# A change to a kernel

A Trainium2 kernel in raw Bass. Each change is traced through the code before it is run; then its result is given, and at the end why.

## The inputs

From the reference program:

~~~python
D_MODEL = 1024
BATCH = 1
SEQ = 256
DEPTH = 2
LRU_WIDTH = D_MODEL // 2
LRU_BLOCKS = 8
LRU_BLOCK = LRU_WIDTH // LRU_BLOCKS
CONV_WIDTH = 4
LRU_C = 8.0
RET_HEADS = 8
RET_DIM = 64
RET_WIDTH = RET_HEADS * RET_DIM
RET_CHUNK = 128
RET_THETA = 10000.0
AB_IN = 2 * LRU_WIDTH + 4 * RET_WIDTH
AB_OUT = LRU_WIDTH + RET_WIDTH
NSA_HEADS = 16
NSA_KV_GROUPS = 4
NSA_HEAD_DIM = 64
NSA_REP = NSA_HEADS // NSA_KV_GROUPS
KV_WIDTH = NSA_KV_GROUPS * NSA_HEAD_DIM
CMP_LEN = 32
CMP_STRIDE = 16
SLC_LEN = 64
SLC_TOPK = 16
WINDOW = 512
NSA_QBLOCK = 32
ROPE_THETA = 500000.0
ROT_DIM = NSA_HEAD_DIM // 4
NSA_IN = NSA_HEADS * NSA_HEAD_DIM + 6 * KV_WIDTH + 3 * NSA_HEADS
FFN_HIDDEN = ((8 * D_MODEL // 3 + 255) // 256) * 256
EPS = 1e-6
NEG = -1e30
BIG = 1e30
N_EVEN = (DEPTH + 1) // 2
N_ODD = DEPTH // 2
GRID_W = 64
CTX_LEN = 256
HEAD_DIM = 64
BRANCH_W = 256
N_BRANCH = 4
A_Q_HEADS = 4
A_KV_HEADS = 2
D_Q_HEADS = 4
D_KV_HEADS = 2
FNET_GROUPS = 4
SGU_GROUPS = 4
GROUP_W = 64
def setup_inputs(seed=0):
    out = dict(first_inputs(seed))
    for name, value in second_inputs(seed + 1).items():
        if name != "x":
            out[name + "_2"] = value
    return out
def setup_inputs(seed=0):
    import zlib
    import numpy as np
    out = dict(_drawn_inputs(seed))
    spreads = {}
    factors = {'attn_norm': 4.966,
     'conv_b': 2.922,
     'gate_a_b': 8.0,
     'gate_x_b': 8.0,
     'cmp_pe_k': 8.0,
     'cmp_pe_v': 32.118,
     'ffn_norm': 5.9,
     'final_norm': 5.69,
     'ctx_2': 4.615,
     'norm_w_2': 8.0,
     'b_ada_2': 3.622,
     'qn_a_2': 8.0,
     'kn_a_2': 8.0,
     'qn_d_2': 8.0,
     'kn_d_2': 8.0,
     'sink_d_2': 8.0,
     'b_sp_2': 8.0,
     'b_merge_2': 8.0}
    for name, (base, spread) in spreads.items():
        noise = np.random.default_rng([zlib.crc32(name.encode()), seed]).standard_normal(out[name].shape)
        drawn = base * np.exp(spread * noise) if base else spread * noise
        out[name] = jnp.asarray(drawn.astype(out[name].dtype))
    for name, factor in factors.items():
        out[name] = (out[name] * factor).astype(out[name].dtype)
    return out
~~~

## The kernel

This version passes the check below. Parts that the changes do not touch are left out, as marked.

~~~python
import numpy as np
import concourse.bass as bass
from concourse import mybir
from contextlib import ExitStack
F32 = mybir.dt.float32
F32R = mybir.dt.float32r
BF16 = mybir.dt.bfloat16
ALU = mybir.AluOpType
ACT = mybir.ActivationFunctionType
AX = mybir.AxisListType
EPS = 1e-6
NSLOT = 3
SLOT = 2048
# ... lines 14 to 19 left out
class Signal:
    def __init__(self, sem):
        self.sem, self.n, self.value = sem, 0, {}
    def tick(self, name=None):
        self.n += 1
        if name is not None:
            self.value[name] = self.n
        return self.sem, 1
    def mark(self, name):
        self.value[name] = self.n
    def now(self):
        return self.sem, self.n
    def of(self, name):
        return self.sem, self.value[name]
class Counting(Signal):
    def of(self, name):
        return self.sem, self.value.get(name, 1)
class Banks:
    def __init__(self, psum):
        self.psum, self.place, self.empty = psum, {}, {}
        self.restart()
    def restart(self):
        self.next, self.holds, self.turns = 0, [None] * 8, {}
# ... lines 43 to 59 left out
    def emptied(self, name, signal):
        self.empty.setdefault(name, {})[signal.sem] = signal.n
# ... lines 62 to 81 left out
def build(nc, A, out):
    ctx = ExitStack()
    with ctx:
# ... lines 85 to 94 left out
        ring = sb("ring", NSLOT * SLOT)
# ... lines 96 to 98 left out
        XX = sb("XX", 8192, F32R)[:, :].rearrange("p (s k n) -> p s k n", s=2, k=8)
        XH, XL = XX[:, 0], XX[:, 1]
# ... lines 101 to 113 left out
        psum = ctx.enter_context(nc.psum_tensor("psum", [128, 4096], F32))
# ... lines 115 to 135 left out
        ident = C("ident")
# ... lines 137 to 164 left out
        def quarter(j):
            src, raw, hi, lo, _ = half(j // 2)
            return [v[:, j % 2 * 512:j % 2 * 512 + 512] for v in (src, raw, hi, lo)]
        def load(e, m):
            src, raw, _, _, j = half(m)
# ... lines 170 to 175 left out
        def high(e, m):
            _, raw, hi, _, j = half(m)
# ... lines 178 to 181 left out
        def low(e, m):
            _, raw, hi, lo, _ = half(m)
# ... lines 184 to 217 left out
        def ring_take(e, rings, cols, shape, **dims):
            n, i = rings.n, rings.n % NSLOT
            rings.n += 1
            e.wait_ge(s_slot[i], 16 * (n // NSLOT + 1))
            return ring[:, i * SLOT:i * SLOT + cols].rearrange(shape, **dims), n
        def tile(e, name, n=1, among=None):
            ap, gone = banks.take(name, n, among)
            for s, v in gone:
                e.wait_ge(s, v)
            return ap
# ... lines 228 to 246 left out
        def features2(e, dst, w, c, name, x=None, xs=NOW):
            for k in range(8):
                if x:
                    x(k)
                last = product2(e, dst, w, k, slice(c, c + 128), XX[:, :, k, xs], k == 0, k == 7)
            last.then_inc(*pe.tick(name))
        def features(e, dst, w, c, name, x=None, xs=NOW, parts=(XH, XL)):
            for k in range(8):
                if x:
                    x(k)
                last = product(e, dst, w, k, slice(c, c + 128), parts[0][:, k, xs], parts[1][:, k, xs], k == 0, k == 7)
            last.then_inc(*pe.tick(name))
        def rows(e, dst, w, t, cols, name, x=None, base=0):
            xs = slice(base + t * 128, base + t * 128 + 128)
            for k in range(8):
                if x:
                    x(k)
                last = product(e, dst, w, k, cols, XH[:, k, xs], XL[:, k, xs], k == 0, k == 7, turned=True)
# ... lines 265 to 328 left out
        def adapted_vector(e, p, src, gain, shift, inv, t, xs, hold=None):
# ... lines 330 to 347 left out
        def run(*work):
            work = list(work)
            while work:
                work = [g for g in work if next(g, g) is not g]
# ... lines 352 to 386 left out
        def parts_scalar(e, p, src, ready, ks=range(8)):
# ... lines 388 to 396 left out
        def residual_tensor(e, flow, p, name, made, c0=0):
# ... lines 398 to 405 left out
        def residual_vector(e, flow, p, q, begun=None):
# ... lines 407 to 447 left out
        def hybrid_tensor(e, flow, rings):
# ... lines 449 to 456 left out
            def values(j):
# ... lines 458 to 462 left out
            def score(t):
                b = tile(e, f"h.score{t}", 2)
                for j in range(2):
                    for p in range(2):
                        r = slice(64 * p, 64 * p + 64)
                        last = e.matmul(b[:, p * 512 + 256 * j:p * 512 + 256 + 128 * j], H.kk[r, t, 128 * j:128 * j + 128],
                                        H.qq[r, t, 128 * j:256], start=True, stop=True)
                last.then_inc(*pe.tick(f"h.score{t}"))
            def retained(t):
# ... lines 472 to 476 left out
                for jt in range(2):
                    for p in range(2):
                        vc = (2 * t + p) * 64
                        last = e.matmul(b[p * 64:p * 64 + 64, 128 * jt:256], H.vv[:, jt, vc:vc + 64],
# ... lines 481 to 487 left out
            def variance(j):
                b = tile(e, f"h.var{j}")
                e.wait_ge(*ac.of(f"h.rsq{j}"))
                for n in range(2):
                    for a in range(2):
                        c = 4 * n + 2 * a
                        last = e.matmul(b[:, c:c + 2], H.sq[:, 2 * j + a, n * 128:(n + 1) * 128], C("bones2", 0, 2), start=True,
                                        stop=True)
                last.then_inc(*pe.tick(f"h.var{j}"))
            def inverse(j):
                b = tile(e, f"h.inv{j}")
                e.wait_ge(*ve.of(f"h.rx{j}"))
                for a in range(2):
                    for n in range(2):
                        last = e.transpose(pairs(f"h.inv{j}")[:, a, n * 128:(n + 1) * 128],
# ... lines 503 to 581 left out
        def hybrid_vector(e, flow):
# ... lines 583 to 588 left out
            for j in range(4):
# ... lines 590 to 592 left out
                _, raw, hi, lo = quarter(j)
# ... lines 594 to 629 left out
            def rotated(p, dst, raw):
                for j in range(2):
                    swapped_vector(e, f"{p}{j}", raw[:, 2 * j:2 * j + 2, :], 2, H.sin, p)
                for j in range(2):
# ... lines 634 to 636 left out
                    e.tensor_tensor(v, v, raw[:, 2 * j:2 * j + 2, :], ALU.add).then_inc(*ve.tick(f"{p}.roped"))
# ... lines 638 to 649 left out
            def centred(j):
                e.wait_ge(*pe.of(f"h.mean{j}"))
                r = H.ro[:, 2 * j:2 * j + 2, :]
                e.scalar_tensor_tensor(out=r, in0=pairs(f"h.mean{j}"), scalar=-1.0, in1=r, op0=ALU.mult,
                                       op1=ALU.add).then_inc(*ve.tick(f"h.centred{j}"))
                banks.emptied(f"h.mean{j}", ve)
            def variance(j):
                e.wait_ge(*pe.of(f"h.var{j}"))
                e.tensor_scalar(H.ms[:, j, :], banks[f"h.var{j}"][:, 0:8], EPS, None, ALU.add).then_inc(*ve.tick(f"h.var{j}"))
# ... lines 659 to 713 left out
            e.scalar_tensor_tensor(out=H.uu, in0=H.uu, scalar=1.0, in1=H.gr, op0=ALU.add, op1=ALU.mult).then_inc(
# ... lines 715 to 730 left out
            for t in range(4):
                e.tensor_tensor_scan(H.conv[:, t, :], H.aa[:, t, :], H.uu[:, t, :], 0.0, ALU.mult, ALU.add).then_inc(
# ... lines 733 to 752 left out
        def hybrid_scalar(e, flow):
            e.dma_start(par[:, :], A["params"]).then_inc(s_const[1], 16)
# ... lines 755 to 758 left out
            for j in range(4):
# ... lines 760 to 763 left out
                _, raw, hi, _ = quarter(j)
                e.activation(hi, raw, ACT.Copy).then_inc(*ac.tick(f"hn.high{j}"))
                if j == 0:
                    e.dma_start(con[:, 0:first], A["consts"][:, 0:first]).then_inc(s_const[2], 16)
# ... lines 768 to 773 left out
            e.dma_start(con[:, first:cut], A["consts"][:, first:cut]).then_inc(s_const[4], 16)
            high_next(e, flow)
            high_next(e, flow)
            e.dma_start(con[:, cut:CN], A["consts"][:, cut:CN]).then_inc(s_const[3], 16)
            inverse_scalar(e, "hn")
            def raw(i, j):
                name = f"h.{'qk'[i]}{j}"
                e.wait_ge(*pe.of(name))
                e.activation(H.raw[i][:, 2 * j:2 * j + 2, :], pairs(name), ACT.Copy).then_inc(*ac.tick(name))
# ... lines 783 to 785 left out
            def out(t):
                e.wait_ge(*pe.of(f"h.ret{t}"))
                e.activation(H.ro[:, t, :], banks[f"h.ret{t}"][:, 0:256], ACT.Copy).then_inc(*ac.tick(f"h.ro{t}"))
# ... lines 789 to 796 left out
            for t in range(4):
                e.wait_ge(*ve.of(f"h.xr{t // 2}"))
                e.activation(H.conv[:, t, :], H.xr[:, t, 0:256], ACT.Identity, scale=P("conv_w", t * 4),
                             bias=P("conv_b", t)).then_inc(*ac.tick(f"h.tap{t}"))
# ... lines 801 to 812 left out
            for j in range(2):
                for g, dst, bias in ((0, H.gr, "ga_b"), (1, H.gi, "gx_b")):
                    e.wait_ge(*pe.of(f"h.gate{g}{j}"))
                    for h in range(2):
                        e.activation(dst[:, 2 * j + h, :], banks[f"h.gate{g}{j}"][:, h * 256:(h + 1) * 256], ACT.Sigmoid,
                                     bias=P(bias, 2 * j + h)).then_inc(*ac.tick(f"h.gate{g}{j}"))
# ... lines 819 to 867 left out
        def hybrid_sync(e, flow, rings):
            xT = A["xT"].rearrange("p (k n) -> p k n", k=8)
            ms = list(flow.ahead())
            for j in range(4):
                e.dma_start(X[:, 2 * j:2 * j + 2, NOW], xT[:, 2 * j:2 * j + 2, :]).then_inc(s_x[j], 16)
                src, raw, _, _ = quarter(j)
                e.dma_start(raw, src).then_inc(s_quarter[j], 16)
# ... lines 875 to 920 left out
        def ffn_vector(e, flow, l, q, beside):
# ... lines 922 to 929 left out
            for c in range(11):
# ... lines 931 to 940 left out
                e.tensor_tensor(F.sg[c % 3], halves(f"{p}.w1.{c}", 0), F.bb[c % 2], ALU.add).then_inc(*ve.tick())
# ... lines 942 to 948 left out
                e.tensor_tensor(F.hh[c % 3], halves(f"{p}.w3.{c}", 0), F.bb[2 + c % 2], ALU.add).then_inc(*ve.tick())
# ... lines 950 to 953 left out
            for m in range(8):
# ... lines 955 to 959 left out
                e.tensor_tensor(X[:, m, NOW], banks[f"{p}.w2.{m}"][:, 0:256], X[:, m, NOW], ALU.add).then_inc(*ve.tick())
                e.wait_ge(*ve.now())
                e.tensor_tensor(X[:, m, NOW], banks[f"{p}.w2.{m}"][:, 256:512], X[:, m, NOW], ALU.add).then_inc(
# ... lines 963 to 968 left out
        def ffn_scalar(e, flow, l, q, beside):
            p = f"f{l}"
            def high(c):
                e.wait_ge(*ve.of(f"{p}.hh.{c}"))
                for k in (2 * c, 2 * c + 1):
                    e.activation(hidden(k)[:, 0, :], F.hh[c % 3][:, k % 2, :], ACT.Copy).then_inc(*ac.tick(f"{p}.yh{k}"))
            def second(n, c):
# ... lines 976 to 978 left out
                e.activation(F.bb[2 * (n == "w3") + c % 2], halves(f"{p}.{n}.{c}", 1), ACT.Copy).then_inc(
                    *ac.tick(f"{p}.{n}.{c}"))
            for c in range(11):
# ... lines 982 to 992 left out
                if l + c == 0:
                    e.activation(identM, ident, ACT.Copy).then_inc(*ac.tick())
                    e.activation(MK[:, 128:416], C("masks"), ACT.Copy).then_inc(*ac.tick("masks"))
                    e.wait_ge(*gp.of("m.zero"))
                    e.activation(M.c[:, :, 0:2], P("cvec", 0, 16).rearrange("p (k v) -> p k v", v=2), ACT.Silu).then_inc(
# ... lines 998 to 1014 left out
        def ffn_gpsimd(e, l, beside):
            p = f"f{l}"
            rms_gpsimd(e, p)
            if l == 0:
                e.wait_ge(*ve.of("h.end"))
                e.wait_ge(*gp.now())
                e.memset(M.c, 0.0).then_inc(*gp.tick("m.zero"))
# ... lines 1022 to 1028 left out
        def ffn_sync(e, flow, l, ahead=()):
            ahead = iter(ahead)
            for c in range(22 + 11):
# ... lines 1032 to 1034 left out
                if l == 0 and c == 8:
                    e.wait_ge(*ve.of("h.end"))
                    e.dma_start(X[:, :, CTX], A["ctxT"].rearrange("p (k n) -> p k n", k=8)).then_inc(s_const[5], 16)
# ... lines 1038 to 1045 left out
        def probs(S, n, u):
            return S[n % 3][:, 0:u.heads * u.J].rearrange("p (q h j) -> p q h j", q=2, h=u.hh)
# ... lines 1048 to 1050 left out
        def scores_tensor(e, p, n, u, query, key):
            v = scored(p, n, u)
            for h in range(u.hh):
                for q in range(2):
                    r = slice(64 * q, 64 * q + 64)
                    t = e.matmul(v[:, q, h, :], query(h)[r], key[r], start=h == 0 or u.mask is None, stop=u.mask is None)
            if u.mask is not None:
                w = u.mask.shape[-1]
                for q in range(2):
                    t = e.matmul(v[:, q, :, u.at:u.at + w], identM, spread(u.mask, u.hh, w), start=False, stop=True)
# ... lines 1061 to 1067 stand in the diff
                b = tile(e, f"{p}.turn{n}", 2 if u.nj * u.heads > 4 else 1, (4,))
                e.wait_ge(*ve.of(f"{p}.scaled{n}"))
                for jt in range(u.nj):
                    for i in range(u.heads):
                        c = (jt * u.heads + i) * 128
                        t = e.transpose(b[0:u.kp, c:c + 128], s[:, i // u.hh, i % u.hh, jt * 128:jt * 128 + u.kp], ident)
                t.then_inc(*pe.tick(f"{p}.turn{n}"))
            scores(0)
            for n in range(N + 3):
                if n + 1 < N:
                    scores(n + 1)
                if n >= 3:
                    values(n - 3, T[(n - 3) % NT])
                for _ in range(steps[n]):
                    next(beside, None)
                if N - 1 <= n <= N and last:
# ... lines 1084 to 1092 stand in the diff
                u = units[n]
                nm, se = small(n, 0, u), small(n, 2, u)
                e.wait_ge(*pe.of(f"{p}.score{n}"))
                e.tensor_reduce(nm, scored(p, n, u), AX.X, ALU.max, negate=True).then_inc(*ve.tick())
# ... lines 1097 to 1101 left out
                if u.sink is not None:
# ... lines 1103 to 1105 left out
                    e.tensor_tensor(se, u.sink[0], nm, ALU.add).then_inc(*ve.tick(f"{p}.max{n}"))
            def scale(n):
# ... lines 1108 to 1110 left out
                if u.sink is not None:
                    e.tensor_tensor(sm, sm, se, ALU.add).then_inc(*ve.tick())
# ... lines 1113 to 1136 left out
        def turned(e, signal, p, n, u, T, a, z):
            e.wait_ge(*pe.of(f"{p}.turn{n}"))
            if n >= len(T):
                e.wait_ge(*pe.of(f"{p}.value{n - len(T)}"))
            dst, src = T[n % len(T)][0:u.kp, a:z], banks[f"{p}.turn{n}"][0:u.kp, a:z]
            if signal is ve:
                e.tensor_copy(dst, src).then_inc(*ve.tick(f"{p}.turned{n}"))
                banks.emptied(f"{p}.turn{n}", ve)
            else:
                e.activation(dst, src, ACT.Copy).then_inc(*ac.tick(f"{p}.turned{n}"))
                banks.emptied(f"{p}.turn{n}", ac)
        def attend_scalar(e, p, units, S, T, beside, steps, share, done=lambda n: None):
# ... lines 1149 to 1163 left out
            for n in range(N + 3):
                if n < N:
                    exps(n)
                if n < N:
                    for _ in range(steps[n]):
                        next(beside, None)
                if n >= 3:
                    done(n - 3)
                if 1 <= n <= N:
                    u = units[n - 1]
                    w = u.nj * u.heads * 128
                    turned(e, ac, p, n - 1, u, T, 0, min(w, 512) if share else w)
                if n >= N:
                    for _ in range(steps[n]):
                        next(beside, None)
            run(beside)
        M = Box()
# ... lines 1181 to 1211 stand in the diff
                    e.wait_ge(*pe.of(f"m.v{u}"))
                    e.tensor_tensor(to, banks[f"m.v{u}"][:, 0:256].rearrange("p (j g v) -> p j g v", j=2, g=4)[:, :, :, 0:2],
                                    bias, ALU.add).then_inc(*ve.tick())
                    banks.emptied(f"m.v{u}", ve)
                    if u % 3 == 2:
                        nw = P("norm_w2", 8 * l, 8).rearrange("p (m a) -> p m a", a=1).to_broadcast([128, 8, 2])
                        e.wait_ge(*ve.now())
                        e.scalar_tensor_tensor(out=MODS[l][:, 8:16, :], in0=MODS[l][:, 8:16, :], scalar=1.0, in1=nw,
# ... lines 1220 to 1226 stand in the diff
                    if u > 1:
                        e.wait_ge(*pe.of(f"m.v{u - 2}"))
                    e.activation(M.buf[u % 2], banks[f"m.{u}"][:, 0:256], ACT.Copy).then_inc(*ac.tick(f"m.{u}"))
                    banks.emptied(f"m.{u}", ac)
                yield
        N = Box()
        N.q, N.tmp = view(0, 2048, **eight), view(2048, 2048, **eight)
        N.kc, N.vc = [view(4096 + 512 * n, 512, **two) for n in range(2)]
        N.bufk, N.bufv = [view(5120 + 960 * n, 960, "p (l n) -> p l n", l=16) for n in range(2)]
        N.vs, N.vw = [view(7040 + 512 * n, 512, "p (t c) -> p t c", t=2) for n in range(2)]
        N.ks, N.kw = [view(8064 + 512 * n, 512, **two) for n in range(2)]
        N.gk, N.gv = view(10112, 60), view(10172, 60)
        N.kcT, N.kct = [view(10232 + 32 * n, 32, **two) for n in range(2)]
        N.vcs = view(10322, 256, "p (g d) -> p g d", g=4)
        N.Tc = view(10578, 512)
        N.gt = view(11090, 96, "p (t c) -> p t c", t=2)
        N.pe2 = view(11186, 64)
        N.S = [view(11250 + 1024 * n, 1024) for n in range(3)]
        N.w2 = view(14340, 128, "p (a c) -> p a c", a=2)
        N.T = [N.Tc] + [view(4096 + 1024 * n, 1024) for n in range(2)]
        N.units, N.at = [], []
        N.last = (14, 17, 20, 23)
        def nsa_part(v, n):
            it, t2, f, _ = N.at[n]
            return v[:, 4 * t2 + 2 * f:4 * t2 + 2 * f + 2, it * 128:it * 128 + 128]
        def nsa_value(n):
            it, t2, f, _ = N.at[n]
            return banks[f"n.value{it}{t2}{f}"][:, 0:256].rearrange("p (h n) -> p h n", h=2)
        N.part, N.value = nsa_part, nsa_value
# ... lines 1256 to 1267 left out
        def nsa_tensor(e, flow, rings):
# ... lines 1269 to 1294 left out
            for t in range(2):
                i = e.transpose(b[:, t * 64:t * 64 + 64], N.tmp[0:64, 0, t * 128:t * 128 + 128], ident[0:64, 0:64])
            i.then_inc(*pe.tick("n.turned.gates"))
            fm(8, "n.kw")
            tm(7, "n.vs")
            tm(9, "n.vw")
# ... lines 1301 to 1314 stand in the diff
            b = tile(e, "n.kcT")
            e.wait_ge(*ac.of("n.cv"))
            for p in range(2):
                g3 = N.gk.rearrange("p (a q n) -> p q a n", a=2, q=2)[:, p]
                t = e.matmul(b[p * 64:p * 64 + 64, 0:30], w2[:, 0, :], g3, start=True, stop=True)
            t.then_inc(*pe.tick("n.kcT"))
            b = tile(e, "n.vcs")
            for g in range(4):
                t = e.matmul(b[0:15, g * 64:g * 64 + 64], N.gv[:, g * 15:g * 15 + 15], w2[:, 1, :], start=True, stop=True)
# ... lines 1324 to 1332 stand in the diff
                    e.wait_ge(*ve.of("nkc.roped"))
                    e.wait_ge(*gp.of("nkw.roped"))
                    e.wait_ge(*ac.of("masks"))
# ... lines 1336 to 1338 left out
                scores_tensor(e, "n", n, N.units[n], lambda h: N.q[:, t2 * 4 + 2 * f + h, it * 128:it * 128 + 128],
                              (N.kcT, N.ks, N.kw)[br][:, t2, 0:N.units[n].J])
            held = {}
            def values(n, T):
# ... lines 1343 to 1351 left out
                for jt in range(N.units[n].nj):
                    for q in range(2):
                        g = 2 * t2 + q
                        v = N.vcs[:, g, :] if br == 0 else (N.vs, N.vw)[br - 1][:, jt, g * 64:g * 64 + 64]
                        t = e.matmul(b[64 * q:64 * q + 64, 0:256], v, T[:, jt * 512 + q * 256:jt * 512 + q * 256 + 256],
# ... lines 1357 to 1359 left out
            def begin(j, ks):
# ... lines 1361 to 1363 left out
                for k in ks:
                    e.wait_ge(*ve.of(f"n.x{N.last[k // 2]}"))
                    t = product(e, held["b"][:, j * 512:j * 512 + 256], w, k, slice(j * 128, j * 128 + 128), XH[:, k, NOW],
                                XL[:, k, NOW], k == 0, k == 7)
                return t
# ... lines 1369 to 1375 stand in the diff
            held["out"].done()
            residual_tensor(e, flow, "n", "nsa_out", None, 1)
            pe.mark("n.end")
        def nsa_vector(e, flow):
            def blocks():
                e.wait_ge(s_pe2, 48)
                for src, dst, what in ((N.kc, N.bufk, 0), (N.vc, N.bufv, 1)):
                    for g in range(4):
                        r = slice((g % 2) * 64, (g % 2) * 64 + 64)
                        for a in range(2):
                            for lh in range(2):
                                sv = src[r, g // 2, lh * 16:lh * 16 + 240].rearrange("p (n l a) -> p a l n", l=8, a=2)
# ... lines 1388 to 1390 left out
                                e.tensor_tensor(dst[a * 64:a * 64 + 64, lh * 8:lh * 8 + 8, g * 15:g * 15 + 15], sv[:, a],
                                                pv.to_broadcast([64, 8, 15]), ALU.add).then_inc(*ve.tick("n.blocks"))
# ... lines 1393 to 1451 left out
            e.tensor_tensor(kc, kc, N.kct[:, :, 0:15], ALU.add).then_inc(*ve.tick("nkc.roped"))
# ... lines 1453 to 1459 left out
            beside = modulation_vector(e)
            for _ in range(2):
                next(beside)
            beside = later(beside)
# ... lines 1464 to 1473 left out
        def nsa_scalar(e, flow):
            e.wait_ge(*pe.of("f0.end"))
            e.dma_start(N.pe2[0:64, :], A["pe"]).then_inc(s_pe2, 16)
            e.dma_start(N.pe2[64:128, :], A["pe"]).then_inc(s_pe2, 16)
            e.dma_start(view(14340, 128), A["cmp_w2"]).then_inc(s_pe2, 16)
# ... lines 1479 to 1511 left out
            beside = modulation_scalar(e)
            for _ in range(2):
                next(beside)
            def done(n):
                if N.at[n][3] == 2:
                    e.wait_ge(*pe.of(f"n.value{n}"))
                    e.activation(N.part(XH, n), N.value(n), ACT.Copy).then_inc(*ac.tick(f"n.xh{n}"))
            attend_scalar(e, "n", N.units, N.S, N.T, beside, evenly(24, 24), True, done)
            residual_scalar(e, flow, "n", "f1", ((ve, 23),))
            ac.mark("n.end")
        def nsa_gpsimd(e):
# ... lines 1523 to 1527 left out
            swapped_gpsimd(e, "nkw", N.kw, N.tmp[:, 2:4, :], 2, C("ncos"), "nkw")
            for c in range(4):
                t = slice(2 * c, 2 * c + 2)
# ... lines 1531 to 1543 stand in the diff
        def gain2(l, v):
            return lambda k: MODS[l][:, 8 + k, v:v + 1]
        def shift2(l, v):
            return lambda k: MODS[l][:, k, v:v + 1]
        SHIFT = MODS[1][:, 0:8, 0:1].to_broadcast([128, 8, 2])
        def context_tensor(e):
            rms = rms_tensor(e, "n01", SQC, lambda k: e.wait_ge(*ac.of(f"n01.sq{k}")))
            yield
            for _ in range(3):
# ... lines 1553 to 1612 left out
        def final_vector(e, flow):
# ... lines 1614 to 1619 left out
            e.tensor_scalar(B.m[:, 0:2], b[:, 0:2], EPS, None, ALU.add).then_inc(*ve.tick())
# ... lines 1621 to 1626 left out
            e.tensor_scalar(B.m[:, 2:4], B.u, EPS, None, ALU.add).then_inc(*ve.tick("fn.mean"))
# ... lines 1628 to 1643 left out
        def final_scalar(e, flow):
            e.wait_ge(*pe.of("fn.sums1"))
            e.activation(B.wide[1], banks["fn.sums1"][:, 0:256], ACT.Copy).then_inc(*ac.tick("fn.part1"))
# ... lines 1647 to 1653 left out
        WS, WQ = SM[:, 520:524], SM[:, 524:528]
# ... lines 1655 to 1666 left out
        def late_scalar(e, L, br):
            p = f"k{L.l}{br}"
            e.wait_ge(*ve.of(f"{p}.late"))
            for a in range(2):
                q = L.R[br][:, a, 0:256]
                e.activation(L.S3[br][:, a, 0:256], q, ACT.Square, bias=WS[:, 2 * br + a:2 * br + a + 1]).then_inc(
                    *ac.tick(f"{p}.sq"))
                e.wait_ge(*ac.now())
                e.activation(q, q, ACT.Identity, scale=P("qkn", L.l * 4 + br * 2),
                             bias=WQ[:, 2 * br + a:2 * br + a + 1]).then_inc(*ac.tick(f"{p}.raw"))
# ... lines 1677 to 1697 left out
        def between_scalar(e, flow, L):
            high_next(e, flow)
            e.wait_ge(*pe.of("n10.inv"))
            e.activation(wide("n10"), banks["n10.inv"][:, 0:256], ACT.Copy).then_inc(*ac.tick("n10.inv"))
# ... lines 1702 to 1761 left out
        MERGED = (0, 3, 2, 1)
        def merge_chunks(n):
            return range(max(1, -(-20 * n // 16)), -(-20 * (n + 1) // 16))
        def keys_tensor(e, flow, L):
            if L.l == 0:
# ... lines 1767 to 1769 left out
                inverse_tensor(e, L, 0)
                outer_tensor(e, flow, L, *OUTER[1])
                inverse_tensor(e, L, 1)
                outer_tensor(e, flow, L, 8, 2)
                rest_tensor(e, flow, L)
            else:
                early_tensor(e, flow, L)
                for c, r in OUTER:
                    outer_tensor(e, flow, L, c, r)
# ... lines 1779 to 1786 stand in the diff
            for br, c in enumerate(QUERIES):
                w = Chunk(flow, f"in_{L.l}", c)
                for a in range(2):
                    b = tile(e, f"k{L.l}{br}.q{a}")
                    for k in range(8):
                        if br + a == 0:
                            e.wait_ge(*ve.of(f"early.x{k}"))
                        for norm in steps.get((br, a, k), ()):
# ... lines 1795 to 1827 left out
        def context_keys_tensor(e, flow, L, norm):
# ... lines 1829 to 1839 left out
            def values(j):
# ... lines 1841 to 1868 left out
        def sums_scalar(e, L, br):
            p, v = f"k{L.l}{br}", sums(L, br)
            e.wait_ge(*pe.of(f"{p}.sums"))
            e.activation(v, banks[f"{p}.sums"][0:v.shape[0], 0:L.NT], ACT.Copy).then_inc(*ac.tick(f"{p}.sums"))
# ... lines 1873 to 1897 left out
        def inverse_tensor(e, L, br):
            p = f"k{L.l}{br}"
            b = tile(e, f"{p}.inv")
            e.wait_ge(*ve.of(f"{p}.rx"))
            for n in range(4):
                t = e.transpose(b[:, n * 128:(n + 1) * 128], L.RX[br][:, n, :, :].rearrange("p h d -> p (h d)"), ident)
            t.then_inc(*pe.tick(f"{p}.inv"))
# ... lines 1905 to 1920 left out
        def squares_vector(e, L, br):
# ... lines 1922 to 1926 left out
            e.tensor_scalar(ms[:, 0:8].rearrange("p (f t h) -> p t f h", f=f, h=2), v[:, :, 2:2 + f, 0:2], EPS, None,
                            ALU.add).then_inc(*ve.tick(f"{p}.kvar"))
            e.tensor_scalar(ms[:, 8:z].rearrange("p (t a h) -> p t a h", a=2, h=2), v[:, :, 0:2, 0:2], 64.0, 64 * EPS,
                            ALU.mult, ALU.add).then_inc(*ve.tick(f"{p}.qvar"))
            banks.emptied(f"{p}.var", ve)
            swapped_vector(e, p, L.T3[br], 3, C("asin"), f"k{br}", L.l + 1)
            if br == 1:
# ... lines 1934 to 1937 left out
                for raw, tmp, _ in parts:
                    e.tensor_tensor(raw, raw, tmp, ALU.add).then_inc(*ve.tick(f"{p}.roped"))
# ... lines 1940 to 1950 left out
        def keys_scalar(e, flow, L):
            l, NT = L.l, L.NT
            def raw(br, a, name, n):
# ... lines 1954 to 1956 left out
                e.activation(L.R[br][:, a, 0:n], v, ACT.Copy, scale=P("qkn", l * 4 + br * 2 + a // 2)).then_inc(
# ... lines 1958 to 2005 left out
        def outer_tensor(e, flow, L, c, r, beside=None):
            l, NT = L.l, L.NT
            w = Chunk(flow, f"in_{l}", c)
            for a in range(2):
                b = tile(e, f"l{l}.o{r}{a}")
                def x(k):
                    if l == 1 and r + a == 0:
                        e.wait_ge(*ve.of(f"n{l}0.x{k}"))
                    if beside:
                        next(beside[a], None)
                features(e, b[:, 0:NT], w, a * 128, f"l{l}.o{r}{a}", x, L.xs())
# ... lines 2017 to 2029 stand in the diff
                low_next(e, flow)
            inverse_vector(e, L, 0)
            low_next(e, flow)
# ... lines 2033 to 2128 left out
        def inner_vector(e, flow, L):
            l, NT = L.l, L.NT
            for r in (3, 2):
                for a in range(2):
# ... lines 2133 to 2135 left out
                    e.scalar_tensor_tensor(out=L.Z[:, r, a, :], in0=L.Z[:, r, a, :], scalar=1.0,
                                           in1=banks[f"l{l}.z{r}{a}"][:, 0:NT], op0=ALU.add, op1=ALU.mult).then_inc(
# ... lines 2138 to 2153 left out
            for v in range(NT // 256):
# ... lines 2155 to 2165 left out
                e.tensor_tensor(y[:, :, 1:128], even[:, :, 1:128], odd, ALU.add).then_inc(*ve.tick())
# ... lines 2167 to 2179 left out
        def branch_high(e, L, i):
            if i == 0:
                e.wait_ge(*ve.of(f"a{L.l}.finished{len(L.units) // 2 - 1}"))
                e.wait_ge(*pe.of(f"l{L.l}.sp1"))
            e.activation(L.ZH[i], L.Z[:, MERGED[i]], ACT.Copy).then_inc(*ac.tick(f"z{L.l}.{i}"))
# ... lines 2185 to 2187 left out
        def gate_scalar(e, L, n):
# ... lines 2189 to 2193 left out
            e.activation(L.SG[n % 2], banks[f"g{l}.{m}.{i}"][:, 0:L.NT], ACT.Sigmoid,
                         bias=P("b_merge", l * 32 + MERGED[i] * 8 + m)).then_inc(*ac.tick(f"g{l}.{m}.{i}"))
            banks.emptied(f"g{l}.{m}.{i}", ac)
        def inner_scalar(e, flow, L):
# ... lines 2198 to 2211 left out
            e.activation(L.Fm[:, 0, :], banks[f"l{l}.f0"][:, 0:NT], ACT.Copy).then_inc(*ac.tick(f"l{l}.f0"))
# ... lines 2213 to 2215 left out
            for v in range(NT // 256):
                yield
                e.wait_ge(*pe.of(f"l{l}.fy{v}"))
                e.activation(L.sines[:, 0:254], banks[f"l{l}.fy{v}"][:, 0:254], ACT.Copy).then_inc(*ac.tick(f"l{l}.fs{v}"))
# ... lines 2220 to 2229 left out
        def layer_tensor(e, flow, rings, L):
# ... lines 2231 to 2233 left out
            def scores(n):
# ... lines 2235 to 2240 left out
            def values(n, T):
# ... lines 2242 to 2280 left out
            for c in range(4):
                w = Chunk(flow, f"out_{l}", c)
                for j in range(2):
                    m = 2 * c + j
                    b = tile(e, f"o{l}.{m}")
                    x = (lambda k: e.wait_ge(*(gp, ve)[k % 2].of(f"M{l}.x{k}"))) if m == 0 else None
# ... lines 2287 to 2289 left out
        def merged_low(e, signal, L, k):
            e.wait_ge(*ac.of(f"M{L.l}.xh{k}"))
            e.wait_ge(*signal.now())
            e.tensor_tensor(L.ML[:, k, :], L.M[:, k, :], L.MH[:, k, :].bitcast(F32), ALU.subtract).then_inc(
                *signal.tick(f"M{L.l}.x{k}"))
        def layer_vector(e, flow, L):
# ... lines 2296 to 2312 left out
            for c in range(4):
                for i in range(4):
# ... lines 2315 to 2318 left out
                    for m in (2 * c, 2 * c + 1):
# ... lines 2320 to 2322 left out
                        if i == 0:
                            e.tensor_tensor(L.M[:, m, :], y, s, ALU.mult).then_inc(*ve.tick(f"y{l}.{m}.{i}"))
# ... lines 2325 to 2337 left out
            for c in range(4):
                low_next(e, flow)
                for j in range(2):
                    m = 2 * c + j
                    e.wait_ge(*pe.of(f"o{l}.{m}"))
                    for v in range(NT // 256):
                        xs = slice(v * 256, v * 256 + 256)
                        e.scalar_tensor_tensor(out=X[:, m, xs], in0=banks[f"o{l}.{m}"][:, xs],
                                               scalar=MODS[l][:, 16 + m, v:v + 1], in1=X[:, m, xs], op0=ALU.mult,
                                               op1=ALU.add).then_inc(*ve.tick(f"o{l}.{m}.{v}"))
# ... lines 2348 to 2354 left out
        def layer_scalar(e, flow, L):
# ... lines 2356 to 2363 left out
            for c in range(4):
                for i in range(4):
# ... lines 2366 to 2369 left out
                    for m in (2 * c, 2 * c + 1):
                        if n > 1:
                            gate_scalar(e, L, n)
                        if i == 3:
                            e.wait_ge(*gp.of(f"u{l}.{n}"))
                            e.activation(L.MH[:, m, :], L.M[:, m, :], ACT.Copy).then_inc(*ac.tick(f"M{l}.xh{m}"))
                        n += 1
            if l == 0:
                e.wait_ge(*pe.of("l0.merged"))
                e.activation(EX[:, 0, :, 256:258], SHIFT, ACT.Copy).then_inc(*ac.tick("early.shift"))
            for c in range(4):
                high_next(e, flow)
                if l == 0:
                    for m in (2 * c, 2 * c + 1):
                        e.wait_ge(*ve.of(f"o{l}.{m}.0"))
                        e.activation(EX[:, 0, m, 0:256], X[:, m, NOW], ACT.Copy, scale=gain2(1, 0)(m)).then_inc(
# ... lines 2386 to 2391 left out
        def layer_gpsimd(e, L):
# ... lines 2393 to 2403 left out
            for c in range(4):
                for i in range(4):
                    for m in (2 * c, 2 * c + 1):
                        if i > 0:
                            e.wait_ge(*ve.of(f"y{l}.{m}.{i}"))
                            e.wait_ge(*gp.now())
                            e.tensor_tensor(L.M[:, m, :], L.M[:, m, :], L.T2[n % 2], ALU.add).then_inc(*gp.tick(f"u{l}.{n}"))
# ... lines 2411 to 2425 left out
        def tensor(e):
            flow, rings = Stream(), Ring()
# ... lines 2428 to 2464 left out
        def sync(e):
            flow, rings = Stream(), Ring()
# ... lines 2467 to 2477 left out
        banks = Banks(psum)
        pe, ve, ac, gp = [Counting(s) for s in (s_pe, s_ve, s_ac, s_gp)]
# ... lines 2480 to 2482 left out
        pe, ve, ac, gp = [Signal(s) for s in (s_pe, s_ve, s_ac, s_gp)]
        for signal, before in zip((pe, ve, ac, gp), counted):
            signal.value.update(before.value)
        with nc.Block() as block:
            @block.tensor
            def _(e):
                tensor(e)
            @block.vector
            def _(e):
                vector(e)
            @block.scalar
            def _(e):
                scalar(e)
            @block.gpsimd
            def _(e):
                gpsimd(e)
            @block.sync
            def _(e):
# ... lines 2501 to 2556 left out
    before = np.where(i[None, :] >= i[:, None], 0.0, NEG)
# ... lines 2558 to 2572 left out
def kernel(**inputs):
    import concourse.bacc as _bacc
    from concourse.bass_utils import run_bass_kernel_spmd as _run
    I = {k: np.asarray(v) for k, v in inputs.items()}
    def cols(w, c=256):
        K, N = w.shape
# ... lines 2579 to 2591 left out
    arr = {"xT": tokens(I["x"][0]), "ctxT": tokens(I["ctx_2"][0]), "consts": constants()}
# ... lines 2593 to 2619 left out
    for l in range(2):
        arr[f"w1_{l}"] = cols(I["ffn_w1"][l])
        arr[f"w3_{l}"] = cols(I["ffn_w3"][l])
        arr[f"w2_{l}"] = np.ascontiguousarray(I["ffn_w2"][l].reshape(22, 128, 8, 128).transpose(2, 0, 1, 3).reshape(
            11, 16, 128, 128).transpose(0, 2, 1, 3)).reshape(11, 128, 2048)
    w = I["nsa_w_in"][0]
    heads = [(2 * t2 + p) * 4 + r for t2 in range(2) for r in range(4) for p in range(2)]
    qcols = np.concatenate([np.arange(h * 64, h * 64 + 64) for h in heads])
    order = np.concatenate([qcols, np.arange(1024, 2560)]).reshape(40, 64)
    for c in list(range(16)) + list(range(24, 28)) + list(range(32, 36)):
        order[c] = order[c][partners(16)]
    arr["nsa_in"] = cols(w[:, order.ravel()])
    g = np.zeros((1, 128, 8, 256), np.float32)
    g[0, :, :, 0:48] = w[:, 2560:].reshape(8, 128, 48).transpose(1, 0, 2)
# ... lines 2634 to 2642 stand in the diff
    arr["ada"] = np.ascontiguousarray(I["w_ada_2"].reshape(2, 4, 2, 128, 3, 4, 256).transpose(0, 4, 1, 3, 5, 2, 6)).reshape(
        24, 128, 2048)
    hd = np.concatenate([np.arange(h * 64, h * 64 + 64) for h in (0, 2, 1, 3)])
    for l in range(2):
        w = I["w_in_2"][l]
# ... lines 2648 to 2653 left out
        arr[f"in_{l}"] = cols(w[:, order])
        arr[f"out_{l}"] = cols(I["w_out_2"][l])
        br = I["w_br_2"][l].copy()
        br[0], br[1] = br[0][hd], br[1][hd]
        gates = I["w_merge_2"][l].reshape(8, 128, 4, 8, 128)
        br = br.reshape(4, 2, 128, 8, 128)
        blocks = []
# ... lines 2661 to 2674 left out
    arr = {k: np.ascontiguousarray(v) for k, v in arr.items()}
    A = {k: nc.dram_tensor(k, v.shape, mybir.dt.from_np(v.dtype), kind="ExternalInput").ap() for k, v in arr.items()}
# ... lines 2677 to 2681 left out
~~~

## The check

Each version is built for the chip and then run in the instruction-level simulator with its race detector on. The run must end, and the outputs must be finite and agree with the reference within bounds. A version can fail by a data race, a semaphore race, a deadlock, NaN or inf, wrong values, a read of memory that it has not written, or a refusal by the build. The simulator fills memory that was never written with NaN and refuses most reads of bytes that still belong to an earlier tile.

## Change 1, to the kernel above

~~~diff
--- before.py
+++ after.py
@@ -1061,7 +1061,7 @@
             t.then_inc(*pe.tick(f"{p}.score{n}"))
         def evenly(N, steps):
             return [-(-(n + 1) * steps // (N + 3)) + -n * steps // (N + 3) for n in range(N + 3)]
-        def attend_tensor(e, p, units, S, T, scores, values, beside, steps, last=None):
+        def attend_tensor(e, p, units, S, T, scores, values, beside, steps, last=None, behind=iter(())):
             N, NT = len(units), len(T)
             def turn(n):
                 u, s = units[n], probs(S, n, units[n])
@@ -1084,9 +1084,12 @@
                     last(n - N + 1)
                 if 1 <= n <= N:
                     turn(n - 1)
+                for _ in range(steps[n]):
+                    next(behind, None)
             if last:
                 last(2)
             run(beside)
+            run(behind)
         def attend_vector(e, p, units, S, T, finish, beside, steps, share):
             N = len(units)
             def maximum(n):
@@ -1181,31 +1184,33 @@
         M.c = C("decay", 0, 256).rearrange("p (k v) -> p k v", v=32)
         M.buf = [C("decay", 256 + 256 * n, 256) for n in range(2)]
         def modulation_tensor(e, rings):
-            for c in range(25):
-                if c > 0 and c % 4 == 0:
-                    u = c // 4 - 1
+            for c in range(24):
+                w, n = ring_take(e, rings, 2048, "p (g k c) -> p g k c", g=4, k=2)
+                if c % 4 == 0:
+                    b = tile(e, f"m.{c // 4}", 1, (7,))
+                if c == 0:
+                    e.wait_ge(*ac.of("m.c"))
+                for k in range(2):
+                    for g in range(4):
+                        t = e.matmul(b[32 * g:32 * g + 32, 0:256], M.c[:, c % 4 * 2 + k, :], w[:, g, k, :],
+                                     start=c % 4 + k == 0, stop=c % 4 + k == 4)
+                t.then_inc(*pe.tick(f"m.{c // 4}"))
+                pe.mark(f"ring{n}")
+                yield
+        def modulation_turns(e):
+            for c in range(24):
+                if c % 4 == 3:
+                    u = c // 4
                     b = tile(e, f"m.v{u}", 1, (7,))
                     e.wait_ge(*ac.of(f"m.{u}"))
                     for j in range(2):
                         t = e.transpose(b[:, 128 * j:128 * j + 128], M.buf[u % 2][:, j * 128:(j + 1) * 128], ident)
                     t.then_inc(*pe.tick(f"m.v{u}"))
-                if c < 24:
-                    w, n = ring_take(e, rings, 2048, "p (g k c) -> p g k c", g=4, k=2)
-                    if c % 4 == 0:
-                        b = tile(e, f"m.{c // 4}", 1, (7,))
-                    if c == 0:
-                        e.wait_ge(*ac.of("m.c"))
-                    for k in range(2):
-                        for g in range(4):
-                            t = e.matmul(b[32 * g:32 * g + 32, 0:256], M.c[:, c % 4 * 2 + k, :], w[:, g, k, :],
-                                         start=c % 4 + k == 0, stop=c % 4 + k == 4)
-                    t.then_inc(*pe.tick(f"m.{c // 4}"))
-                    pe.mark(f"ring{n}")
                 yield
         def modulation_vector(e):
-            for c in range(25):
-                if c > 0 and c % 4 == 0:
-                    u = c // 4 - 1
+            for c in range(24):
+                if c % 4 == 3:
+                    u = c // 4
                     l, m = u // 3, u % 3 * 8
                     to = MODS[l][:, m:m + 8, :].rearrange("p (g j) v -> p j g v", j=2)
                     bias = P("b_ada", 24 * l + m, 8).rearrange("p (g j a) -> p j g a", j=2, a=1).to_broadcast([128, 2, 4, 2])
@@ -1220,7 +1225,7 @@
                                                op0=ALU.add, op1=ALU.mult).then_inc(*ve.tick(f"m.{l}"))
                 yield
         def modulation_scalar(e):
-            for c in range(25):
+            for c in range(24):
                 if c % 4 == 3:
                     u = c // 4
                     e.wait_ge(*pe.of(f"m.{u}"))
@@ -1301,14 +1306,14 @@
             fm(0, "n.q0")
             fm(1, "n.q1")
             fm(2, "n.q2")
-            for src, name in ((N.bufk, "k"), (N.bufv, "v")):
-                w, n = ring_take(e, rings, 1024, "p (m c) -> p m c", m=16)
+            w, n = ring_take(e, rings, 2048, "p (i m c) -> p i m c", i=2, m=16)
+            e.wait_ge(*ve.of("n.blocks"))
+            for i, (src, name) in enumerate(((N.bufk, "k"), (N.bufv, "v"))):
                 b = tile(e, f"n.c{name}")
-                e.wait_ge(*ve.of("n.blocks"))
                 for m in range(16):
-                    t = e.matmul(b[0:64, 0:60], w[:, m, :], src[:, m, :], start=m == 0, stop=m == 15)
+                    t = e.matmul(b[0:64, 0:60], w[:, i, m, :], src[:, m, :], start=m == 0, stop=m == 15)
                 t.then_inc(*pe.tick(f"n.c{name}"))
-                pe.mark(f"ring{n}")
+            pe.mark(f"ring{n}")
             fm(3, "n.q3")
             w2 = N.w2
             e.wait_ge(s_pe2, 48)
@@ -1324,9 +1329,10 @@
             t.then_inc(*pe.tick("n.vcs"))
             e.wait_ge(*ve.of("n.kcT"))
             rope_tensor(e, "nkc", N.kcT[:, :, 0:15], 2, C("p8"), n=15)
-            beside = modulation_tensor(e, rings)
+            beside, turns = modulation_tensor(e, rings), modulation_turns(e)
             for _ in range(2):
                 next(beside)
+                next(turns)
             def scores(n):
                 it, t2, f, br = N.at[n]
                 if n == 0:
@@ -1369,7 +1375,7 @@
             def last(i):
                 for j, ks in (((0, (0, 1, 2, 3)),), ((1, (0, 1, 2, 3)),), ((0, (4, 5)), (1, (4, 5))))[i]:
                     begin(j, ks)
-            attend_tensor(e, "n", N.units, N.S, N.T, scores, values, beside, evenly(24, 24), last)
+            attend_tensor(e, "n", N.units, N.S, N.T, scores, values, beside, evenly(24, 24), last, turns)
             for j in range(2):
                 t = begin(j, range(6, 8))
             t.then_inc(*pe.tick("n.begun"))
@@ -1531,13 +1537,13 @@
                 swapped_gpsimd(e, f"nq{c}", N.q[:, t, :], N.tmp[:, t, :], 2, C("ncos"), f"nq{c}")
             gp.mark("n.end")
         def nsa_ahead(e, rings):
-            for name, src in (("cmp_k1", A["cmp_k1"]), ("cmp_v1", A["cmp_v1"]), ("ada0", A["ada"][0])):
+            for name, src in (("cmp_1", A["cmp_1"]), ("ada0", A["ada"][0]), ("ada1", A["ada"][1])):
                 ring_load(e, rings, name, src)
                 yield
         def nsa_sync(e, flow, rings):
             for c in range(11):
                 load_next(e, flow)
-            for c in range(1, 24):
+            for c in range(2, 24):
                 ring_load(e, rings, f"ada{c}", A["ada"][c])
             for c in range(4):
                 load_next(e, flow)
@@ -1779,8 +1785,7 @@
                 all_keys_tensor(e, flow, L)
                 outer_tensor(e, flow, L, 8, 2)
                 inverse_tensor(e, L, 0)
-                rest_tensor(e, flow, L)
-                inverse_tensor(e, L, 1)
+                rest_tensor(e, flow, L, 1)
         def early_tensor(e, flow, L):
             norms = [rms_tensor(e, f"n1{v}", SQM[v], lambda k, v=v: e.wait_ge(*ac.of(f"n1{v}.sq{k}"))) for v in range(2)]
             steps = {(0, 1, 0): norms, (0, 1, 4): norms, (1, 0, 1): norms[:1], (1, 1, 4): norms[1:]}
@@ -2017,13 +2022,15 @@
                 if beside:
                     run(beside[a])
             w.done()
-        def rest_tensor(e, flow, L):
+        def rest_tensor(e, flow, L, br=None):
             l, NT = L.l, L.NT
             w = Chunk(flow, f"in_{l}", 9)
             for j in range(L.nt // 2):
                 b = tile(e, f"l{l}.vt{j}")
                 for t in range(2):
                     rows(e, b[:, t * 256:(t + 1) * 256], w, 2 * j + t, slice(0, 256), f"l{l}.vt{j}")
+                    if br is not None and j + t == 0:
+                        inverse_tensor(e, L, br)
             w.done()
         def outer_vector(e, flow, L):
             if L.l == 0:
@@ -2634,9 +2641,8 @@
     arr["nsa_gates"] = g.reshape(1, 128, 2048)
     arr["nsa_out"] = cols(I["nsa_w_out"][0][qcols])
     arr["pe"] = np.ascontiguousarray(np.concatenate([I["cmp_pe_k"][0].T, I["cmp_pe_v"][0].T], 1))
-    for n in "kv":
-        arr[f"cmp_{n}1"] = np.ascontiguousarray(I[f"cmp_{n}_w1"][0].reshape(16, 128, 64).transpose(1, 0, 2)).reshape(
-            128, 1024)
+    arr["cmp_1"] = np.concatenate([I[f"cmp_{n}_w1"][0].reshape(16, 128, 64).transpose(1, 0, 2).reshape(128, 1024)
+                                   for n in "kv"], 1)
     arr["cmp_w2"] = np.zeros((128, 128), np.float32)
     arr["cmp_w2"][0:64, 0:64] = I["cmp_k_w2"][0][:, partners(16)]
     arr["cmp_w2"][0:64, 64:128] = I["cmp_v_w2"][0]
~~~

### Trace

**Step 1. The hunks.**
- `attend_tensor`: new generator `behind`, advanced `steps[n]` times after `turn(n - 1)`, and drained at the end.
- `modulation_tensor`: 24 trips, transposes removed. `modulation_turns`: the transposes, at c%4==3, bank 7.
- `modulation_vector`, `modulation_scalar`: 24 trips; the vector work moves from c=4u+4 to c=4u+3.
- `nsa_tensor`: one 2048-column ring take replaces two of 1024; one `ring{n}` mark; `turns` is built, advanced twice and passed on.
- `nsa_ahead`, `nsa_sync`: loads become cmp_1, ada0, ada1, then ada2 to ada23.
- `keys_tensor`, `rest_tensor`: for layer 1, `inverse_tensor(e, L, 1)` moves between the first and second `rows` of `vt0`.
- Host: `cmp_1` is both arrays side by side.

**Step 2. Ring counts.** Loads on the sync queue: 1 cmp + 2 in `nsa_ahead` + 22 in `range(2, 24)` = 25. Takes on the tensor queue: 1 + 24 = 25. Before, 2 + 24 = 26 on both sides. The take waits `16 * (n // NSLOT + 1)` on `s_slot[n % 3]`, and both counters drop by one, so later users keep matching numbers. `nsa_ahead` still yields three times and fills three slots. `ring_load` is left out.

**Step 3. Host layout against the view.** Each part of `cmp_1` is [128, 1024], concatenated on axis 1 to [128, 2048]. The view `"p (i m c)"` with i=2, m=16 gives c=64; i=0 is k at columns 0–1023, i=1 is v. `w[:, i, m, :]` is 64 columns, as before. SLOT is 2048 elements, so it fits exactly.

**Step 4. Release of the combined slot.** Could the combined slot be reloaded between the k and v groups? `pe.mark(f"ring{n}")` stands after the loop, so its value is the tick of `n.cv`. The wait on `n.blocks` is hoisted ahead of both groups; the name is ticked by every block add, for `N.bufk` and `N.bufv`, so its final value covers both sources.

**Step 5. Step counts.** With `evenly(24, 24)` there are 27 trips: `steps` is 1 for n=0..7, 0 at 8, 1 for 9..16, 0 at 17, 1 for 18..25, 0 at 26. Two items run first, so c=2 falls at n=0, c=3 at n=1, c=4 at n=2; then c=7 at n=5, c=11 at 10, c=15 at 14, c=19 at 19, c=23 at 23. Each generator has 22 items left and 24 steps, so the final `run(behind)` does no transposes. For the default `iter(())`, `next(behind, None)` returns None and `run` drops it.

**Step 6. Bank 7 order.** n=1: beside writes the last of `m.0`, `turn(0)` goes to bank 4, then behind takes `m.v0` in bank 7. That take waits for `banks.emptied("m.0", ac)`, and `e.wait_ge(*ac.of("m.0"))` covers the data. n=2: beside takes bank 7 for `m.1`, after `emptied("m.v0", ve)`. The sequence m.0, m.v0, m.1, m.v1, … is the old one. Accumulation is safe too: `start=c % 4 + k == 0` opens each group and the transposes come only after the fourth chunk, never inside a group. At the end, c=23 gives `m.5`, and `m.v5` follows at n=23.

**Step 7. The tile held by `last`.** Does `held["b"]` take bank 7 between `m.5` and `m.v5`? `last(0)` runs at n=23, before behind. In the old code `m.v5` was at c=24, n=24, also after `last(0)` with `m.5` already done. The allocation order m.5, held, m.v5 is the same, so the change adds no bank conflict there.

**Step 8. Cycle through the scalar engine.** PE n=1 waits ac `m.0` at its end. ACT n=1 runs `exps(1)`, then the copy of `m.0`, before `done` and `turned(0)`. `exps(1)` depends on score 1, issued in PE trip 0; the copy needs `m.0`, issued before `turn(0)`. The copy of u also waits `m.v{u-2}`, four steps older than `m.v{u-1}`. ACT therefore does not need the end of PE trip 1 to produce it. At n=23 the same holds, since 23 < N keeps the copy before `turned`.

**Step 9. Cycle through the vector engine.** VE's wait for `m.v0` now needs PE to pass `turn(0)`, which waits ve `scaled0`. If VE ran its step before `scale(0)`, both would stop. The old code needed VE to empty `m.v0` while PE stood in trip 2 before `turn(1)`. VE's trip order and the body of `later` are left out, so this stays unproved. The removal of the 25th trip on VE keeps its step paired with the new PE step. `m.1` at n=2 finds its bank released a step earlier than before.

**Step 10. M.buf reuse.** ACT writes `M.buf[u % 2]` after `pe.of(f"m.v{u - 2}")`, the last reader of that buffer. The names and indices in `modulation_vector` shift together: c=3 gives u=0, c=23 gives u=5 and ticks `m.1`. `MODS` gets the same six writes.

**Step 11. `rest_tensor` in layer 1.** The `vt0` tile is taken, `rows` fills columns 0–255, `inverse_tensor` takes its own tile, then `rows` fills 256–511 of `vt0`. If L.nt is 2, the tile order vt0, inv is unchanged; with more, vt1 follows inv. Does a reader start after the first `rows`? The second tick of `l1.vt0` overwrites the name's value, and the counted first pass carries that final value, so a consumer waits for both halves. The second half's start may clear written bits over the bank, but the first half has finished accumulating, and the Trainium skill's PSUM page says only bits are cleared, not data.

**Step 12. A cycle at `k11.rx`.** PE now waits `ve.of("k11.rx")` before completing `vt0` and before `w.done()` of chunk 9. It would hang if VE or ACT waited for `vt0`, or for chunk 9's buffer, before producing that value. The printed chain is var, `ms`, then the unseen root and `rx`; none of it names `vt0`. Where `low_next` and the `vt0` evacuation stand for layer 1 is left out.

**Step 13. Weighing.** Ring counts, layouts, bank order, accumulation groups and name values all close on printed lines. The riskiest accesses are the early `inverse_tensor` wait and VE's wait for the later `m.v{u}`; hidden order could make either a deadlock, but no printed line does. For bank 7, the riskiest new placement is the `m.v{u}` take, closed by `e.wait_ge(*ac.of(f"m.{u}"))` with `banks.emptied(f"m.{u}", ac)`. The forecast is a pass, with a hang as the main alternative.

Verdict before the run: it passes the check (chance of passing: 80 in 100).

### Result

The version passed the check. It also gave the right result on a Trainium2 chip.

## Why change 1 passed

A near version failed with a data race:

~~~text
PsumBankConflict: PSUM bank conflict (core 0): PE WRITE(psum) and the earlier DVE READ(psum) both use PSUM bank 7, partitions 0-31, and nothing orders them: the earlier instruction is DVE instruction #407 and engine PE is only synchronized with DVE instructions through #400.
Prior Instruction I-10652 : DVE TensorTensor wait:S[tensor_did]>=156 out=[dt.float32@MOD_set:[[100, 128], [2, 2], [4, 4], [1, 2]]] in=[dt.float32@psum_set+3840:[[4096, 128], [32, 8], [1, 2]], dt.float32@par_set+72:[[232, 128], [1, 2], [2, 4], [0, 2]]] op=AluOpType.add  update:S[vector_did]++1
[cut]
~~~

From that version to this one (the hunks that bear on the fault; 5 others are left out):

~~~diff
--- before.py
+++ after.py
@@ -1182,36 +1185,38 @@
         M.buf = [C("decay", 256 + 256 * n, 256) for n in range(2)]
         def modulation_tensor(e, rings):
-            for c in range(25):
-                if c > 0 and c % 4 == 0:
-                    u = c // 4 - 1
+            for c in range(24):
+                w, n = ring_take(e, rings, 2048, "p (g k c) -> p g k c", g=4, k=2)
+                if c % 4 == 0:
+                    b = tile(e, f"m.{c // 4}", 1, (7,))
+                if c == 0:
+                    e.wait_ge(*ac.of("m.c"))
+                for k in range(2):
+                    for g in range(4):
+                        t = e.matmul(b[32 * g:32 * g + 32, 0:256], M.c[:, c % 4 * 2 + k, :], w[:, g, k, :],
+                                     start=c % 4 + k == 0, stop=c % 4 + k == 4)
+                t.then_inc(*pe.tick(f"m.{c // 4}"))
+                pe.mark(f"ring{n}")
+                yield
+        def modulation_turns(e):
+            for c in range(24):
+                if c % 4 == 3:
+                    u = c // 4
+                    b = tile(e, f"m.v{u}", 1, (7,))
                     e.wait_ge(*ac.of(f"m.{u}"))
-                    if u > 0:
-                        e.wait_ge(*ve.of(f"m.read{u - 1}"))
                     for j in range(2):
-                        t = e.transpose(b[:, 256 + 128 * j:384 + 128 * j], M.buf[u % 2][:, j * 128:(j + 1) * 128], ident)
+                        t = e.transpose(b[:, 128 * j:128 * j + 128], M.buf[u % 2][:, j * 128:(j + 1) * 128], ident)
                     t.then_inc(*pe.tick(f"m.v{u}"))
-                if c < 24:
-                    w, n = ring_take(e, rings, 2048, "p (g k c) -> p g k c", g=4, k=2)
-                    if c == 0:
-                        b = tile(e, "m.bank", 1, (7,))
-                        e.wait_ge(*ac.of("m.c"))
-                    for k in range(2):
-                        for g in range(4):
-                            t = e.matmul(b[32 * g:32 * g + 32, 0:256], M.c[:, c % 4 * 2 + k, :], w[:, g, k, :],
-                                         start=c % 4 + k == 0, stop=c % 4 + k == 4)
-                    t.then_inc(*pe.tick(f"m.{c // 4}"))
-                    pe.mark(f"ring{n}")
                 yield
         def modulation_vector(e):
-            for c in range(25):
-                if c > 0 and c % 4 == 0:
-                    u = c // 4 - 1
+            for c in range(24):
+                if c % 4 == 3:
+                    u = c // 4
                     l, m = u // 3, u % 3 * 8
                     to = MODS[l][:, m:m + 8, :].rearrange("p (g j) v -> p j g v", j=2)
                     bias = P("b_ada", 24 * l + m, 8).rearrange("p (g j a) -> p j g a", j=2, a=1).to_broadcast([128, 2, 4, 2])
                     e.wait_ge(*pe.of(f"m.v{u}"))
-                    e.tensor_tensor(to, banks["m.bank"][:, 256:512].rearrange("p (j g v) -> p j g v", j=2, g=4)[:, :, :, 0:2],
-                                    bias, ALU.add).then_inc(*ve.tick(f"m.read{u}"))
-                    banks.emptied("m.bank", ve)
+                    e.tensor_tensor(to, banks[f"m.v{u}"][:, 0:256].rearrange("p (j g v) -> p j g v", j=2, g=4)[:, :, :, 0:2],
+                                    bias, ALU.add).then_inc(*ve.tick())
+                    banks.emptied(f"m.v{u}", ve)
                     if u % 3 == 2:
                         nw = P("norm_w2", 8 * l, 8).rearrange("p (m a) -> p m a", a=1).to_broadcast([128, 8, 2])
@@ -1227,6 +1232,6 @@
                     if u > 1:
                         e.wait_ge(*pe.of(f"m.v{u - 2}"))
-                    e.activation(M.buf[u % 2], banks["m.bank"][:, 0:256], ACT.Copy).then_inc(*ac.tick(f"m.{u}"))
-                    banks.emptied("m.bank", ac)
+                    e.activation(M.buf[u % 2], banks[f"m.{u}"][:, 0:256], ACT.Copy).then_inc(*ac.tick(f"m.{u}"))
+                    banks.emptied(f"m.{u}", ac)
                 yield
         N = Box()
~~~

The weakest place is bank 7, which the modulation sums, their transposes and the Vector read use in turn. `modulation_vector` reads `m.v{u}` while PE goes on to the matmuls of `m.{u+1}`. In the passing version those matmuls open with `b = tile(e, f"m.{c // 4}", 1, (7,))`. `tile` waits on each `s, v` in `gone`, and the read is recorded by `banks.emptied(f"m.v{u}", ve)`. The kernel before the change had the same per-group tiles. Moving the transposes into `modulation_turns` keeps the order m.0, m.v0, m.1.

The near version took `m.bank` once, at c == 0, and put the transposes in columns 256 to 511. Its only wait on the Vector read, `m.read{u - 1}`, stood before the next transposes, four chunks later. The message shows a DVE read at `psum_set+3840`, which is 7 × 512 + 256, and a PE write to bank 7 that nothing orders with it. The PE instruction is cut off; likely it is a matmul of the next group into columns 0 to 255.

Disjoint columns do not help. The message counts by bank and partitions, and the Trainium skill's PSUM page gives the same rule: guard by bank and quadrant, not by address. The near version on a chip: not run.

The trace in hindsight. Step 6 decided it: `m.1` takes bank 7 "after `emptied("m.v0", ve)`", exactly the ordering the near version lacked. Step 13 overstates with "all close on printed lines": the body of `Banks.take`, which yields the waits, and `ring_load` are left out. The step counts recompute correctly: zeros at n = 8, 17 and 26, c = 3 at n = 1, c = 23 at n = 23; ring loads and takes are both 25. Steps 2, 7, 9, 11 and 12 rest partly on left-out lines; for step 7 the take of `held["b"]` is not printed. Step 10 counts six writes to `MODS`; with the two `scalar_tensor_tensor` updates at u = 2 and u = 5 there are eight, the same before and after. The pass settles the possible cycles in steps 9 and 12: neither stops the run.

To carry over. When work sharing one PSUM bank is split or reordered across generators, check that each PE write to the bank waits for the last read by another engine, even where the columns are disjoint.
